# A change to a kernel

A Trainium2 kernel in Tile. Each change is traced through the code before it is run; then its result is given, and at the end why.

## The inputs

From the reference program:

~~~python
D_MODEL = 1024
BATCH = 1
SEQ = 512
DEPTH = 1
PLE_DIM = 256
HEAD_DIM = 64
D_CONF = 3 * D_MODEL // 8
D_SHORT = 3 * D_MODEL // 8
D_POOL = D_MODEL - D_CONF - D_SHORT
D_IN = 2 * D_CONF + 3 * D_SHORT + D_POOL
IN_SPLITS = tuple(int(v) for v in np.cumsum([D_CONF, D_CONF, D_SHORT, D_SHORT, D_SHORT]))
CONF_KERNEL = 31
SHORT_KERNEL = 3
POOL_WINDOWS = (2, 4, 8, 16)
N_POOL_GROUPS = len(POOL_WINDOWS)
POOL_GROUP = D_POOL // N_POOL_GROUPS
N_EXPERTS = 32
TOP_K = 4
D_EXPERT = D_MODEL
SWIGLU_LIMIT = 7.0
SWIGLU_ALPHA = 1.702
MOE_BLOCK = 128
LN_EPS = 1e-5
DEEPNORM_ALPHA = float((2 * DEPTH) ** 0.25)
DEEPNORM_BETA = float((8 * DEPTH) ** -0.25)
ATTN_WIDTH = D_MODEL // 2
ATTN_HEADS = 8
ATTN_HEAD_DIM = ATTN_WIDTH // ATTN_HEADS
DILATED_PAIRS = ((128, 1), (512, 4), (2048, 16))
ATTN_BLOCK = 128
ROPE_THETA = 10000.0
HGRN_WIDTH = D_MODEL - ATTN_WIDTH
HGRN_EXPAND = 128
HGRN_HEADS = HGRN_WIDTH // HGRN_EXPAND
HGRN_CHUNK = 16
NORM_EPS = 1e-6
def setup_inputs(seed=0):
    out = dict(first_inputs(seed))
    for name, value in second_inputs(seed + 1).items():
        if name != "x":
            out[name + "_2"] = value
    return out
def setup_inputs(seed=0):
    import zlib
    import numpy as np
    out = dict(_drawn_inputs(seed))
    spreads = {}
    factors = {'conv_a_b': 2.698,
     'ln_a_b': 3.908,
     'router_b': 2.71,
     'b_gate_up': 7.932,
     'b_down': 5.238,
     'norm1_w_2': 4.296,
     'hgrn_norm_w_2': 6.846,
     'norm2_w_2': 13.47,
     'final_norm_w_2': 7.444}
    for name, (base, spread) in spreads.items():
        noise = np.random.default_rng([zlib.crc32(name.encode()), seed]).standard_normal(out[name].shape)
        drawn = base * np.exp(spread * noise) if base else spread * noise
        out[name] = __import__('jax').numpy.asarray(drawn.astype(out[name].dtype))
    for name, factor in factors.items():
        out[name] = (out[name] * factor).astype(out[name].dtype)
    return out
~~~

## The kernel

This version passes the check below. Parts that the changes do not touch are left out, as marked.

~~~python
from contextlib import ExitStack
import numpy as np
import concourse.bass as bass
import concourse.tile as tile
from concourse import mybir
from concourse.bass import ds
from concourse._compat import with_exitstack
F32 = mybir.dt.float32
F32R = mybir.dt.float32r
I32 = mybir.dt.int32
U32 = mybir.dt.uint32
AF = mybir.ActivationFunctionType
ALU = mybir.AluOpType
AX = mybir.AxisListType
PSUM = bass.MemoryType.PSUM
DRAM = bass.MemoryType.DRAM
ENG = mybir.EngineType
T = 512
D = 1024
NE = 32
CAP, CAPS, NL = 96, 64, 14
XB = 32
# ... lines 23 to 25 left out
BIG = 4096.0
# ... lines 27 to 29 left out
C_ID, C_TRI, C_ONE, C_SLOT, C_E, C_TOK, C_NTR, C_INVW, C_FIX, C_J = (
    0, 128, 256, 384, 640, 672, 676, 677, 679, 711)
C_KEY, C_MOD, C_HALF, C_CAP = 743, 775, 807, 809
NC1 = 810
C_AC, C_AM, C_COS, C_SIN, C_HM = 0, 512, 1024, 1152, 1280
NC2 = C_HM + 7 * 128
def constants():
    p = np.arange(128)
    c = np.zeros((128, NC1), np.float32)
    c[:, C_ID:C_ID + 128] = np.eye(128)
    c[:, C_TRI:C_TRI + 128] = p[:, None] < p[None, :]
    c[:, C_ONE:C_ONE + 128] = 1.0
# ... lines 42 to 52 stand in the diff
    for t in range(2):
        for g in range(2):
            w = 2 ** (2 * t + g + 1)
            r = slice(64 * g, 64 * g + 64)
            c[r, C_INVW + t] = 1.0 / w
            c[r, C_FIX + 16 * t:C_FIX + 16 * t + 16] = w / np.minimum(np.arange(1, 17), w)
    c[:, C_J:C_J + XB] = np.arange(XB)
    d = np.zeros((128, NC2), np.float32)
    s = np.arange(512)
    delta = p[:, None] + 384 - s[None, :]
    cnt = ((delta >= 0) & (delta <= 128)).astype(np.float32)
    cnt += (delta >= 0) & (delta % 4 == 0)
    cnt += (delta >= 0) & (delta % 16 == 0)
    d[:, C_AC:C_AC + 512] = cnt
    d[:, C_AM:C_AM + 512] = np.where(cnt > 0, 0.0, -3.0e38)
# ... lines 68 to 71 left out
    ss, tt = p[:, None], p[None, :]
# ... lines 73 to 77 left out
def prepare(i):
# ... lines 79 to 92 left out
    lb = a["lb_logits_2"]
# ... lines 94 to 118 left out
class Stream:
    def __init__(self, nc, places, parts):
        self.nc, self.free, self.hls, self.ahead = nc, list(places), parts, len(parts) - 1
        self.plan, self.units, self.raw, self.parts = [], [], {}, {}
        self.nl = self.ns = self.pos = self.nh = 0
        self.half, self.hold, self.done = None, False, None
    def add(self, pieces, dest=None):
        i = 0
        for ap, shape in pieces:
            rows = 1024 // shape[-1]
            for r in range(0, shape[0] if len(shape) == 2 else 1, rows):
                n = 1 if len(shape) == 1 else min(rows, shape[0] - r)
                self.plan.append((ap, shape) if len(shape) == 1 else (ap[:, r:r + n], (n, shape[1])))
                self.units.append((n * shape[-1], dest and dest[i]))
                i += 1
    def loads(self, queue=None):
        while not self.hold and self.nl < len(self.plan) and self.free:
            ap, shape = self.plan[self.nl]
            place = self.free.pop(0)
            t = place[:, :int(np.prod(shape))]
            self.raw[self.nl] = (t, place)
            if len(shape) == 2:
                t = t.rearrange("p (a b) -> p a b", a=shape[0])
            (queue or self.nc.sync).dma_start(t, ap)
            self.nl += 1
# ... lines 144 to 169 left out
    def get(self, held=0):
        i = self.pos
        self.loads()
        end = min(len(self.units), max(i + 1, i + 1 + self.ahead - held))
        while self.ns < end:
            self._lo()
            self._hi()
        self._lo()
        self.pos += 1
        return self.parts.pop(i)
class Chunks:
    def __init__(self, nc):
        self.nc, self.free, self.plan, self.raw = nc, [], [], {}
        self.nl = self.pos = 0
        self.limit, self.hold = 0, False
        self.tail, self.last = 0, ()
    def give(self, *places):
        self.free += places
        self.loads()
    def loads(self):
        while not self.hold and self.nl < min(self.limit, len(self.plan)):
            ok = [i for i, (n, p) in enumerate(self.free) if self.nl < len(self.plan) - self.tail or n in self.last]
            if not ok:
                return
            self.raw[self.nl] = place = self.free.pop(ok[0])
            self.nc.sync.dma_start(place[1], self.plan[self.nl]())
            self.nl += 1
    def get(self):
        self.loads()
        self.pos += 1
        return self.raw[self.pos - 1][1]
    def release(self, n):
        for i in sorted(self.raw)[:n]:
            self.free.append(self.raw.pop(i))
        self.loads()
@with_exitstack
def kernel_body(ctx: ExitStack, tc: tile.TileContext, h, out, dbg=None):
    nc = tc.nc
    V, S, P, G = nc.vector, nc.scalar, nc.tensor, nc.gpsimd
    stt, tt, ts = V.scalar_tensor_tensor, V.tensor_tensor, V.tensor_scalar
    act = S.activation
    ctx.enter_context(tc.manual_schedule())
    keep = ctx.enter_context(tc.tile_pool(name="keep", bufs=1))
    dram = ctx.enter_context(tc.tile_pool(name="dram", bufs=1, space=DRAM))
    psum = ctx.enter_context(tc.tile_pool(name="psum", bufs=1, space=PSUM))
    L = lambda f, *a: (lambda: f(*a))
    def bank(tag="mm", bufs=6):
        return psum.tile([128, 512], F32, tag=tag, bufs=bufs, name=tag)
    def tbank():
        return bank("tr", 2)
    def mm3(o, a, b, start, stop):
        P.matmul(o, a[0], b[0], start=start, stop=False)
        P.matmul(o, a[0], b[1], start=False, stop=False)
        P.matmul(o, a[1], b[0], start=False, stop=stop)
    def split(hi, lo, src):
        S.copy(hi, src)
        tt(lo, src, hi, op=ALU.subtract)
    def show(name, ap):
        if dbg is not None and name in dbg:
            G.dma_start(dbg[name], ap)
    hd = dram.tile([640, D], F32, name="hd")
    acc = dram.tile([640, D], F32, name="acc")
    pcol = keep.tile([128, NPC], F32, name="pcol")
    cst = keep.tile([128, NC1], F32, name="cst")
    ident = cst[:, C_ID:C_ID + 128]
    ones = cst[:, C_ONE:C_ONE + 128]
    sm = keep.tile([128, 128], F32, name="sm")
    eps = keep.tile([128, 2], F32, name="eps")
    lbc = keep.tile([128, 12], F32, name="lbc")
    eps2 = keep.tile([128, 1], F32, name="eps2")
    l0, l1 = pcol[:, PC_L0:PC_L0 + 4], pcol[:, PC_L1:PC_L1 + 4]
    lm, lb, om = lbc[:, 0:4], lbc[:, 4:8], lbc[:, 8:12]
# ... lines 242 to 244 left out
    kw = [keep.tile([128, 2048], F32, name=f"kw{i}") for i in range(2)]
    made = {}
    def kh(i, when):
        if (i, when) not in made:
            made[i, when] = keep.tile([128, 2, 1024], F32R, tag=f"kh{i}", name="kh")
# ... lines 250 to 252 left out
    zz = {}
    def new_zz(shape=(4, 576)):
        zz[0] = keep.tile([128, *shape], F32, tag="zz", name="zz")
        return zz[0]
# ... lines 257 to 260 left out
        return keep.tile([128, 576], dt, tag=f"z{i}", name=f"z{i}")[:p, :n]
    def rstd(o, var, e, scale=1.0):
        act(out=o, in_=var, func=AF.Sqrt, bias=eps[:, e:e + 1], scale=scale)
        V.reciprocal(out=o, in_=o)
# ... lines 265 to 267 left out
    def plan_cols(c0, dest=(None, None)):
# ... lines 269 to 272 left out
    with ExitStack() as first:
        ring = first.enter_context(tc.tile_pool(name="ring", bufs=1))
        work = first.enter_context(tc.tile_pool(name="work", bufs=1))
        btp = first.enter_context(tc.tile_pool(name="btp", bufs=1))
        btab = btp.tile([128, 1024], F32R, name="btab")
        posm = btp.tile([128, 4, NE], F32, name="posm")
        R = btp.tile([128, 4, NE, 3], F32, name="R")
        sel = btp.tile([128, 6, NE], F32R, name="sel")
        rt = btp.tile([128, 192], F32, name="rt")
        ids = btp.tile([1, NE], I32, name="ids")
        tiny = btp.tile([128, 256], F32, name="tiny")
        exi = btp.tile([128, 2 * XB], I32, name="exi")
        off = btp.tile([128, XB], F32, name="off")
        rw_ = [ring.tile([128, 2048], F32, name=f"rw{i}") for i in range(4)]
        rh = ring.tile([128, 2, 1024], F32R, tag="rh", name="rh")
        whole = {("k", i): w for i, w in enumerate(kw)} | {("r", i): w for i, w in enumerate(rw_)}
        parts_ = {n: halves(w) for n, w in whole.items()}
        st = Stream(nc, [p for n in (("k", 0), ("r", 0), ("k", 1), ("r", 1), ("r", 2), ("r", 3)) for p in parts_[n]],
                    [L(kh, i, 1) for i in range(5)] + [lambda: two(rh)])
        mo = Chunks(nc)
        def slot(tag, shape, dt=F32, name=None):
            return (keep if tag in ("y4", "y5", "y6", "y7") else work).tile(shape, dt, tag=tag, name=name or tag)
        zw = work.tile([128, 4, 576], F32, tag="zw", name="zw")
        new_zz()
        def zs(i, n=512, dt=F32, p=128):
            if i >= 8:
                return zk(i, n, dt, p)
            if i >= 4:
                return zw[:p, i - 4, :n]
            return work.tile([128, 576], dt, tag=f"z{i}", name=f"z{i}")[:p, :n]
# ... lines 303 to 317 left out
        plan_x(3)
        for j in range(2, 17, 2):
            n = min(2, 17 - j)
            st.add([(h["w_in"][:, j:j + n].rearrange("p j k c -> p j (k c)"), (n, 1024))])
        for n in range(2):
            for k in range(2):
                st.add([(h["w_out"][:, 4 * k:4 * k + 4, 512 * n:512 * n + 512], (4, 512))])
        wg = h["ple_w_gate"].rearrange("(k p) c -> p k c", p=128)
        wp = h["ple_w_proj"].rearrange("(k p) c -> p k c", p=128)
# ... lines 327 to 343 stand in the diff
        def plan_gu(i):
            for k in range(8):
                mo.plan.append(lambda k=k: h["w_gate_up"][expert(i), 128 * k:128 * k + 128].rearrange("a p c -> (a p) c"))
        def plan_d(i):
            for k in range(4):
                mo.plan.append(lambda k=k: h["w_down"][expert(i), k].rearrange("a p c -> (a p) c"))
        for i in range(NE):
            plan_gu(i)
# ... lines 352 to 359 stand in the diff
                a = halves(w)
                if n not in given and all(any(x is y for y in st.free) for x in parts_[n]):
                    given.add(n)
                    mo.give((n, w))
        st.done = spare
        st.loads()
        pair, wpair = [bank(), bank()], {}
        def project_pair(j, q):
            w = wpair[j, q // 2]
            for k in (2 * q, 2 * q + 1):
                c = 128 * (k % 4)
                mm3(pair[j], [p[:, c:c + 128] for p in w], (xh[k // 4][:, k % 4], xl[k // 4][:, k % 4]), k == 0, k == 7)
        wpair[0, 0] = st.get()
        st.get()
# ... lines 374 to 540 left out
        tt(ca[2], ca[2], pcv[1], op=ALU.add)
# ... lines 542 to 576 left out
        for hf in range(2):
# ... lines 578 to 585 left out
        hTh = [slot(f"s{j}", [128, 4, T], F32R) for j in range(2)]
        hTl = [slot(f"s{2 + j}", [128, 4, T], F32R) for j in range(2)]
# ... lines 588 to 610 left out
        def sums_start(t):
            for hf in range(2):
                r = hh[t, hf]
                act(out=r, in_=r, func=AF.Copy, scale=ALPHA)
                G.dma_start(acc[128 * t:128 * t + 128, 512 * hf:512 * hf + 512], r)
# ... lines 616 to 627 left out
        rw = zs(12)
# ... lines 629 to 660 left out
        bd = slot("y4", [3 * NE, D], F32R)
# ... lines 662 to 668 left out
        def split_biases():
            b2 = bts.rearrange("p a b -> p (a b)")
            S.copy(btab, b2)
            for r in (1, 3):
                q = slice(32 * r, 32 * r + 32)
                tt(btab[q], b2[q], btab[q], op=ALU.subtract)
        og = [None] * 4
        def gate0(t):
            og[t] = bank()
            for kk in range(8):
                c, k = kk // 4, kk % 4
                mm3(og[t], (hTh[c][:, k, 128 * t:128 * t + 128], hTl[c][:, k, 128 * t:128 * t + 128]),
                    [q[:, 512 * (k % 2):512 * (k % 2) + 512] for q in wg_[kk // 2]], kk == 0, kk == 7)
        wg_ += [st.get(3), st.get(3)]
        ln_b(2)
        gate0(0)
        gate0(1)
        sums_start(0)
        ln_a(3)
        ln_c(2)
# ... lines 689 to 701 stand in the diff
        hot = zs(13)
# ... lines 703 to 711 stand in the diff
        mi = scr[:, 32:64].bitcast(U32).rearrange("p (t k) -> p t k", t=4)
# ... lines 713 to 815 stand in the diff
            ts(nb, over, 0.0, None, op0=ALU.is_gt)
            for b in range(1, 5):
                stt(nb, over, float(CAP * b), nb, op0=ALU.is_gt, op1=ALU.add)
        def extra_b():
            o = tbank()
            P.matmul(o[0:NE, 0:1], cst[0:NE, C_TRI:C_TRI + NE], nb, start=True, stop=True)
            tt(ends, o[0:NE, 0:1], nb, op=ALU.add)
            ts(le, cst[0:NE, C_J:C_J + XB], ends, None, op0=ALU.is_ge)
        def extra_c():
            o = tbank()
            P.matmul(o[:, 0:XB], ones[0:NE], le, start=True, stop=True)
            P.matmul(o[:, XB:2 * XB], nb.to_broadcast([NE, 128]), le, start=True, stop=True)
            P.matmul(o[:, 2 * XB:2 * XB + 1], ones[0:NE], nb, start=True, stop=True)
            ts(exi[:, 0:XB], o[:, 0:XB], float(NE - 1), None, op0=ALU.min)
# ... lines 830 to 850 stand in the diff
            if i >= NE - 2:
                onehot[i] = o
            q = tbank()
            for j in range(2 if large(i) else 1):
                for t in range(4):
                    P.matmul(q[:, 4 * j:4 * j + 3], o[:, t, 128 * j:128 * j + 128], R[:, t, place[i]], start=t == 0, stop=t == 3)
            hots[i] = q
        def find_x(o, r):
            q = tbank()
            for t in range(4):
                P.matmul(q[:CAP, 0:3], o[:, t], r[:, t], start=(t == 0), stop=(t == 3))
            hots[-1] = q
        def find_c(i):
            q = hots.pop(i)
            two_ = i >= 0 and large(i)
# ... lines 866 to 874 left out
            ts(a[:p, 0:1], q[:p, 2:3], -1.0, cst[:p, C_NTR:C_NTR + 1], op0=ALU.add, op1=ALU.mult)
            tt(x[:p], a[:p, 0:1], q[:p, 0:1], op=ALU.add)
            idx[i], gate[i], gate2[i] = x, a[:, 2:3], a[:, 3:4]
        bsel = {}
        def pick(i):
            r = place[i]
            bsel[i] = t = btp.tile([128, 320], F32R, tag="bs", bufs=2, name="bs")
            S.copy(t[:, 0:128].rearrange("p (a b) -> p a b", a=2), sel[:, 2:4, r:r + 1].to_broadcast([128, 2, 64]))
            if large(i):
                S.copy(t[:, 128:320].rearrange("p (a b) -> p a b", a=6), sel[:, :, r:r + 1].to_broadcast([128, 6, 32]))
        def gather(i):
            n = CAP if i < 0 or large(i) else CAPS
            x = slot(("y5" if i == 0 else "y4") if i >= 0 else "y0", [128, D])
# ... lines 888 to 927 stand in the diff
            o = [bank() for _ in range(2 + b)]
            up[i] = o
            s_ = bsel.pop(i)
            for g in range(2):
                P.matmul(o[g], s_[:, 0:128], btab[:, 512 * g:512 * g + 512], start=True, stop=False)
            if b:
                for g in range(2):
                    P.matmul(o[2], s_[:, 128 + 64 * g:256 + 64 * g], btab[:, 512 * g:512 * g + 512],
                             start=g == 0, stop=False)
            w, n0 = [], 4 if b else 1
            for c in range(8):
                w.append(mo.get())
                for f in pre.get(c, ()):
                    f()
                for g in range(2):
                    for hf in range(2):
                        c0 = 1024 * g + 512 * hf
                        P.matmul(o[g][64 * hf:64 * hf + 64], x[:, c, 0:CAPS], w[c][:, c0:c0 + 512], start=False, stop=c == 7)
                if (c + 1) % n0 == 0:
                    if b:
                        for k in range(c + 1 - n0, c + 1):
                            for j in range(4):
                                c0 = 1024 * (j < 2) + 512 * (j % 2)
# ... lines 951 to 956 left out
        def swiglu(pg, pu, z, gate):
            g, u, s = z
            ts(g, pg, 7.0, None, op0=ALU.min)
            act(out=s, in_=g, func=AF.Sigmoid, scale=1.702)
            ts(u, pu, 7.0, -7.0, op0=ALU.min, op1=ALU.max)
            stt(u, u, 1.0, g, op0=ALU.add, op1=ALU.mult)
            if gate is None:
                tt(u, u, s, op=ALU.mult)
            else:
                stt(u, u, gate, s, op0=ALU.mult, op1=ALU.mult)
            return u
        def activate(i):
            o = up.pop(i)
            acts[i] = [swiglu(o[0], o[1], [zs(j) for j in range(3)], gate[i])]
            if large(i):
                q = slice(64, 128)
                acts[i].append(swiglu(o[2][q], o[2][0:64], [zs(j)[q] for j in (3, 12, 13)], gate2[i][q]))
        def turn(i):
            n = CAP if large(i) else CAPS
            x = XT[i % 2] = slot(f"y{i % 2}", [128, 8, n])
            m = 512 // n // 4 * 4
            for g in range(0, 8, m):
                q = tbank()[:, 0:m * n].rearrange("p (c s) -> p c s", c=m)
                for c in range(m):
                    P.transpose(q[:, c], X[i][:n, 128 * (g + c):128 * (g + c) + 128], ident[:n, :n])
                S.copy(x[:, g:g + m], q)
# ... lines 983 to 997 left out
        def down(i, pre={}, post={}):
# ... lines 999 to 1002 left out
            for c in range(4):
# ... lines 1004 to 1006 left out
                for k in (2 * c, 2 * c + 1):
                    hf, q = divmod(k, 4)
                    for n in range(2):
                        c0 = D * (k % 2) + 512 * n
                        P.matmul(o[0][64 * n:64 * n + 64], a[:, q, 64 * hf:64 * hf + 64], w[c][:, c0:c0 + 512],
                                 start=k == 0, stop=k == 7)
                if (c + 1) % n0 == 0:
# ... lines 1014 to 1019 left out
                    mo.release(n0)
                for f in post.get(c, ()):
                    f()
        def finish(i):
            o = downs.pop(i)
            y = slot("y5", [128, D])
            n = CAPS
            for j in range(2):
                S.copy(y[0:CAPS, 512 * j:512 * j + 512], o[0][64 * j:64 * j + 64])
            if large(i):
                n = CAP
                t = zs(12, p=64)
                S.copy(t, o[1][64:128])
                for j in range(2):
                    r = slice(32 * j, 32 * j + 32)
# ... lines 1035 to 1120 stand in the diff
            for i, n in enumerate(names):
                G.dma_start(row["six"][2 * i:2 * i + 2], h[n].rearrange("a (b c) -> (a b) c", b=2))
        def spread_rows():
            new_zz()
            for i, n in enumerate(names):
                for hf in range(2):
                    j = 2 * i + hf
                    o = tbank()
                    P.matmul(o, ident[0:6, j:j + 1].to_broadcast([6, 128]), row["six"], start=True, stop=True)
                    row[n, hf] = zk(8 + j)
                    S.copy(row[n, hf], o)
        for i in range(NE):
            pre, post = {0: [], 1: []}, {2: [], 4: [], 5: []}
            if i > 1:
# ... lines 1135 to 1140 stand in the diff
                post[5].append(L(find_c, i + 2))
            if i == NE - 1:
# ... lines 1143 to 1155 stand in the diff
            r = slice(64 * (e % 2), 64 * (e % 2) + 64)
            q = tbank()
            for t in range(4):
                P.transpose(q[:, 128 * t:128 * t + 128], onehot[e][:, t, 0:128], ident)
            S.copy(HT[r], q[r].rearrange("p (t s) -> p t s", t=4))
        def load_sums():
            for t in range(4):
                rest.append(keep.tile([128, D], F32, tag=f"y{4 + t}", name="rest"))
                G.dma_start(rest[t], acc[128 * t:128 * t + 128])
        def finish_parts(e):
            o = downs.pop(e)[0]
            p = slice(64 * (e % 2), 64 * (e % 2) + 64)
            for n in range(2):
                c, r = slice(512 * n, 512 * n + 512), slice(64 * n, 64 * n + 64)
                S.copy(ys[p, 0, c], o[r])
# ... lines 1171 to 1181 left out
        down(NE - 2, pre={0: [L(activate, NE - 1)], 1: [L(act, eps2, eps[:, 0:1], AF.Sqrt), load_sums]},
             post={0: [spread_rows], 2: [L(turn_act, NE - 1)],
                   3: [L(turn_hot, NE - 2), L(turn_hot, NE - 1), ahead]})
        down(NE - 1, pre={0: [L(finish_parts, NE - 2)]},
             post={0: [L(add_rest, 0), L(add_rest, 1), ahead], 1: [L(add_rest, 2), L(add_rest, 3), ahead],
# ... lines 1187 to 1192 left out
    st = st2
# ... lines 1194 to 1196 left out
    for c0 in (0, 512, 1024, 3072):
# ... lines 1198 to 1211 left out
    def turn_tokens(src, dst_hi, dst_lo, t, second=True):
        c = slice(128 * t, 128 * t + 128)
        todo = []
        for hf in range(2):
# ... lines 1216 to 1234 left out
    with tc.tile_pool(name="mix", bufs=1) as mx_:
# ... lines 1236 to 1616 left out
        gs = {}
# ... lines 1618 to 1643 left out
        for hf in range(2):
# ... lines 1645 to 1684 left out
~~~

## The check

Each version is built for the chip and then run in the instruction-level simulator with its race detector on. The run must end, and the outputs must be finite and agree with the reference within bounds. A version can fail by a data race, a semaphore race, a deadlock, NaN or inf, wrong values, a read of memory that it has not written, or a refusal by the build. The simulator fills memory that was never written with NaN and refuses most reads of bytes that still belong to an earlier tile. Tile gives a tile its slot at its first write; tiles of one tag take their slots in the order in which the code first writes them, while other ready work may be reordered; a deadlock over slots is found when the kernel is built.

## Change 1, to the kernel above

~~~diff
--- before.py
+++ after.py
@@ -42,11 +42,11 @@
     c[:, C_SLOT:C_SLOT + 128] = p[None, :] % 64
     c[:, C_SLOT + 128:C_SLOT + 256] = np.where(p < 96, p, p - 32)[None, :]
     c[:, C_KEY:C_KEY + 32] = 31 - np.arange(32)
-    c[:, C_KEY], c[:, C_KEY + 1] = 2 * BIG * 64, BIG * 64
+    c[:, C_KEY] = BIG * 64
     c[:, C_MOD:C_MOD + 32] = p[:, None] % 32 == np.arange(32)[None, :]
     c[:, C_HALF] = p < 64
     c[:, C_HALF + 1] = p >= 64
-    c[:, C_CAP] = np.where(p < NL, CAP, CAPS)
+    c[:, C_CAP] = np.where((p > 0) & (p < NL), CAP, CAPS)
     c[:, C_E:C_E + 32] = np.arange(32)
     c[:, C_TOK:C_TOK + 4] = p[:, None] + 128 * np.arange(4)
     c[:, C_NTR] = -(512.0 + p)
@@ -327,17 +327,19 @@
         for n in range(2):
             for k in range(2):
                 st.add([(wg[:, 4 * k:4 * k + 4, 512 * n:512 * n + 512], (4, 512))])
-            st.add([(wp[:, :, 512 * n:512 * n + 512], (2, 512))])
-        place = [0, 1]
-        big, small = list(range(2, NL)), list(range(NL, NE))
-        for kind in (0, 1, 0, 1, 0) * 5 + (1, 0, 1, 0, 0):
+            for m in range(2 - 2 * n):
+                st.add([(wp[:, :, 512 * m:512 * m + 512], (2, 512))])
+        place = [0]
+        big, small = list(range(1, NL)), list(range(NL, NE))
+        for kind in (1, 0) * 3 + (1, 0, 1, 0, 0) * 5:
             place.append((big if kind else small).pop(0))
-        assert sorted(place) == list(range(NE)) and not any(r < NL for r in place[-2:])
+        large = lambda i: 0 < place[i] < NL
+        assert sorted(place) == list(range(NE)) and not any(large(i) for i in (NE - 2, NE - 1))
         reg = {}
         def expert(i):
             r = place[i]
-            if r < 2:
-                return ds(r, 1)
+            if r == 0:
+                return ds(0, 1)
             if r not in reg:
                 reg[r] = nc.values_load(ids[0:1, r:r + 1], engines=[ENG.SP], min_val=0, max_val=NE - 1)
             return ds(reg[r], 1)
@@ -352,8 +354,8 @@
             if i:
                 plan_d(i - 1)
         plan_d(NE - 1)
-        mo.limit = 20
-        mo.tail, mo.last = 8, {("r", i) for i in range(4)} | {"rh", "zw", "s1", "s3"}
+        mo.limit = 8
+        mo.tail, mo.last = 0, {("r", i) for i in range(4)} | {"rh", "zw", "s1", "s3"}
         given = set()
         def spare():
             for n, w in whole.items():
@@ -689,13 +691,17 @@
         rstd(bns(3)[:, 14:15], bns(3)[:, 13:14], 0)
         ln_b(3)
         sums_start(1)
-        mo.give(("zw", work.tile([128, 2304], F32, tag="zw", name="zw2")[:, 0:2048]))
+        zw2 = work.tile([128, 2304], F32, tag="zw", name="zw2")
         gate0(2)
         ln_c(3)
         split(ph, pl, pT)
         S.copy(bd, bd3)
         tt(bd[64:96], bd3[64:96], bd[64:96], op=ALU.subtract)
         lgp = router()
+        split_biases()
+        tt(lm, l0, l1, op=ALU.max)
+        tt(lb, l0, lm, op=ALU.subtract)
+        tt(om, l1, lm, op=ALU.subtract)
         gate0(3)
         lg = tiny[:, 96:224].rearrange("p (t e) -> p t e", t=4)
         lp = lgp[:, 0:256].rearrange("p (t e) -> p t e", t=4)
@@ -703,9 +709,7 @@
         scr = zs(12)
         lr = scr[:, 0:128].rearrange("p (t e) -> p t e", t=4)
         S.copy(lr, lp[:, :, 32:64])
-        sums_start(2)
-        sums_start(3)
-        mo.give(("zz", new_zz((2304,))[:, 0:2048]))
+        act(out=lbc[:, 4:12], in_=lbc[:, 4:12], func=AF.Exp)
         tt(lg, lp[:, :, 0:32], lr, op=ALU.add)
         tt(lg, lg, rbt[:, None, :].to_broadcast([128, 4, 32]), op=ALU.add)
         mx = scr[:, 0:32].rearrange("p (t k) -> p t k", t=4)
@@ -713,103 +717,114 @@
         mf = scr[:, 64:80].rearrange("p (t k) -> p t k", t=4)
         ge = scr[:, 80:96].rearrange("p (t k) -> p t k", t=4)
         gs = scr[:, 96:100]
+        pos0, gat0 = scr[:, 176:180], scr[:, 160:176].rearrange("p (t k) -> p t k", t=4)
+        Mc = scr[:, 384:512].rearrange("p (t e) -> p t e", t=4)
+        Mt = scr[:, 128:160]
         for t in range(4):
             V.max(out=mx[:, t], in_=lg[:, t])
             V.max_index(out=mi[:, t], in_max=mx[:, t], in_values=lg[:, t])
         V.tensor_copy(mf, mi[:, :, 0:4])
         tt(ge, mx[:, :, 0:4], mx[:, :, 0:1].to_broadcast([128, 4, 4]), op=ALU.subtract)
         act(out=ge, in_=ge, func=AF.Exp)
-        tt(lm, l0, l1, op=ALU.max)
-        tt(lb, l0, lm, op=ALU.subtract)
-        tt(om, l1, lm, op=ALU.subtract)
-        act(out=lbc[:, 4:12], in_=lbc[:, 4:12], func=AF.Exp)
         sg0 = []
         for t in range(4):
             sg0.append(zs(t))
             act(out=sg0[t], in_=og[t], func=AF.Sigmoid)
-        tt(lm, lb, om, op=ALU.add)
-        V.reciprocal(out=lm, in_=lm)
-        tt(lb, lb, lm, op=ALU.mult)
-        ts(om, lb, -1.0, 1.0, op0=ALU.mult, op1=ALU.add)
-        V.tensor_reduce(out=gs, in_=ge, axis=AX.X, op=ALU.add)
-        V.reciprocal(out=gs, in_=gs)
-        tt(ge, ge, gs[:, :, None].to_broadcast([128, 4, 4]), op=ALU.mult)
+        sums_start(2)
+        sums_start(3)
         hot4 = hot.rearrange("p (t k e) -> p t k e", t=4, k=4)
         iota_e = cst[:, C_E:C_E + 32]
         tt(hot4, mf[:, :, :, None].to_broadcast([128, 4, 4, 32]),
            iota_e[:, None, None, :].to_broadcast([128, 4, 4, 32]), op=ALU.is_equal)
-        wp0 = st.get(3)
         M = tiny[:, 96:224].rearrange("p (t e) -> p t e", t=4)
         gat = scr[:, 256:384].rearrange("p (t e) -> p t e", t=4)
+        V.tensor_reduce(out=M, in_=hot4.rearrange("p t k e -> p t e k"), axis=AX.X, op=ALU.add)
+        def earlier():
+            for t in range(3):
+                tt(Mc[:, t + 1], Mc[:, t], M[:, t], op=ALU.add)
+            tt(Mt, Mc[:, 3], M[:, 3], op=ALU.add)
+        V.memset(Mc[:, 0], 0.0)
+        earlier()
         cnt = tbank()
-        V.tensor_reduce(out=M, in_=hot4.rearrange("p t k e -> p t e k"), axis=AX.X, op=ALU.add)
-        for t in range(4):
-            P.matmul(cnt[:, 0:NE], ones, M[:, t], start=t == 0, stop=t == 3)
-        big_ = slot("y2", [128, 2, 512])
-        gh = big_[:, 0].rearrange("p (t k e) -> p t k e", t=4, k=4)
-        tt(gh, hot4, ge[:, :, :, None].to_broadcast([128, 4, 4, 32]), op=ALU.mult)
-        V.tensor_reduce(out=gat, in_=gh.rearrange("p t k e -> p t e k"), axis=AX.X, op=ALU.add)
-        g3 = slot("y0", [128, 4, 96], F32R)
-        for i in range(3):
-            if i != 1:
-                S.copy(g3[:, :, 32 * i:32 * i + 32], gat)
-        tt(g3[:, :, 32:64], gat, g3[:, :, 0:32], op=ALU.subtract)
+        P.matmul(cnt[:, 0:4], cst[:, C_TRI:C_TRI + 128], M[:, :, 0], start=True, stop=False)
+        P.matmul(cnt[:, 0:4], ones, Mc[:, :, 0], start=False, stop=True)
+        P.matmul(cnt[:, 32:64], ones, Mt, start=True, stop=True)
+        V.tensor_reduce(out=gs, in_=ge, axis=AX.X, op=ALU.add)
+        V.reciprocal(out=gs, in_=gs)
+        tt(ge, ge, gs[:, :, None].to_broadcast([128, 4, 4]), op=ALU.mult)
+        tt(gat0, hot4[:, :, :, 0], ge, op=ALU.mult)
+        V.tensor_reduce(out=R[:, :, 0, 1], in_=gat0, axis=AX.X, op=ALU.add)
+        ts(pos0, M[:, :, 0], -BIG, BIG, op0=ALU.mult, op1=ALU.add)
+        tt(pos0, pos0, cnt[:, 0:4], op=ALU.add)
+        gh = zw2[:, 0:512].rearrange("p (t k e) -> p t k e", t=4, k=4)
+        wide = zw2[:, 1024:2048]
+        def gates():
+            tt(gh, hot4, ge[:, :, :, None].to_broadcast([128, 4, 4, 32]), op=ALU.mult)
+            V.tensor_reduce(out=gat, in_=gh.rearrange("p t k e -> p t e k"), axis=AX.X, op=ALU.add)
+            g3 = slot("y0", [128, 4, 96], F32R)
+            for i in range(3):
+                if i != 1:
+                    S.copy(g3[:, :, 32 * i:32 * i + 32], gat)
+            tt(g3[:, :, 32:64], gat, g3[:, :, 0:32], op=ALU.subtract)
+            return g3
         key, rank, rcol = rt[:, 0:32], rt[:, 32:64], rt[:, 64:65]
         perm = rt[:, 96:128]
         rk = rt[:, 128:144].rearrange("p (t k) -> p t k", t=4)
-        wide = slot("y3", [128, 1024])
         def rank_a():
-            stt(key, cnt[:, 0:NE], 64.0, cst[:, C_KEY:C_KEY + NE], op0=ALU.mult, op1=ALU.add)
+            stt(key, cnt[:, 32:64], 64.0, cst[:, C_KEY:C_KEY + NE], op0=ALU.mult, op1=ALU.add)
             w3 = wide.rearrange("p (e f) -> p e f", e=32)
             tt(w3, key[:, None, :].to_broadcast([128, 32, 32]), key[:, :, None].to_broadcast([128, 32, 32]), op=ALU.is_gt)
             V.tensor_reduce(out=rank, in_=w3, axis=AX.X, op=ALU.add)
-            h2 = big_[:, 1].rearrange("p (a e) -> p a e", e=32)
+            h2 = zw2[:, 512:1024].rearrange("p (a e) -> p a e", e=32)
             tt(h2, hot.rearrange("p (a e) -> p a e", e=32), rank[:, None, :].to_broadcast([128, 16, 32]), op=ALU.mult)
             V.tensor_reduce(out=rt[:, 128:144], in_=h2, axis=AX.X, op=ALU.add)
             tt(hot4, rk[:, :, :, None].to_broadcast([128, 4, 4, 32]),
                iota_e[:, None, None, :].to_broadcast([128, 4, 4, 32]), op=ALU.is_equal)
             V.tensor_reduce(out=M, in_=hot4.rearrange("p t k e -> p t e k"), axis=AX.X, op=ALU.add)
+            earlier()
+            stt(perm, rank, 1.0, cst[:, C_MOD:C_MOD + NE], op0=ALU.mult, op1=ALU.mult, accum_out=rcol)
+            ts(perm, iota_e, rcol, None, op0=ALU.is_equal)
             ts(posm, M, -BIG, BIG, op0=ALU.mult, op1=ALU.add)
         def rank_b():
             tt(gh, hot4, ge[:, :, :, None].to_broadcast([128, 4, 4, 32]), op=ALU.mult)
             V.tensor_reduce(out=R[:, :, :, 1], in_=gh.rearrange("p t k e -> p t e k"), axis=AX.X, op=ALU.add)
-            stt(perm, rank, 1.0, cst[:, C_MOD:C_MOD + NE], op0=ALU.mult, op1=ALU.mult, accum_out=rcol)
-            ts(perm, iota_e, rcol, None, op0=ALU.is_equal)
             for i in range(6):
                 if i in (2, 3):
                     ts(sel[:, i], perm, cst[:, C_HALF + i - 2:C_HALF + i - 1], None, op0=ALU.mult)
                 else:
                     ts(sel[:, i], perm, 0.0, None, op0=ALU.mult)
-        def ple_gate(o, ks):
-            for kk in ks:
-                st.hold = kk >= 6
-                if kk % 2 == 0:
-                    w = st.get()
-                c, k = kk // 4, kk % 4
-                for t in range(4):
-                    mm3(o[t], (hTh[c][:, k, 128 * t:128 * t + 128], hTl[c][:, k, 128 * t:128 * t + 128]),
-                        [q[:, 512 * (k % 2):512 * (k % 2) + 512] for q in w], kk == 0, kk == 7)
-            sg = []
-            if 7 not in ks:
-                return
-            for t in range(4):
-                s = zs(t)
-                act(out=s, in_=o[t], func=AF.Sigmoid)
-                sg.append(s)
-            return sg
-        def ple_proj(hf, sg, w, ts_=range(4)):
+            tt(lm, lb, om, op=ALU.add)
+            V.reciprocal(out=lm, in_=lm)
+            tt(lb, lb, lm, op=ALU.mult)
+            ts(om, lb, -1.0, 1.0, op0=ALU.mult, op1=ALU.add)
+        def ple_proj(w, ts_, to):
             for t in ts_:
                 o = bank()
                 for k in range(2):
                     mm3(o, (ph[:, k, 128 * t:128 * t + 128], pl[:, k, 128 * t:128 * t + 128]),
                         [q[:, 512 * k:512 * k + 512] for q in w], k == 0, k == 1)
-                tt(sg[t], sg[t], o, op=ALU.mult)
-        def ple_sum(hf, sg, gT, ts_=range(4)):
-            for t in ts_:
-                b = bank()
-                P.matmul(b, gT[:, 128 * t:128 * t + 128], bd[:, 512 * hf:512 * hf + 512], start=True, stop=True)
-                tt(sg[t], sg[t], b, op=ALU.add)
-                G.dma_start(acc[128 * t:128 * t + 128, 512 * hf:512 * hf + 512], sg[t], accum_op=ALU.add)
+                to(t, o)
+        def ple_bias(hf, t):
+            b = bank()
+            P.matmul(b, gT[:, 128 * t:128 * t + 128], bd[:, 512 * hf:512 * hf + 512], start=True, stop=True)
+            c = acc[128 * t:128 * t + 128, 512 * hf:512 * hf + 512]
+            if hf == 0:
+                tt(sg0[t], sg0[t], b, op=ALU.add)
+                G.dma_start(c, sg0[t], accum_op=ALU.add)
+            else:
+                z = zs(t)
+                S.copy(z, b)
+                G.dma_start(c, z, accum_op=ALU.add)
+        wg1 = []
+        def gate1(t):
+            o, s_ = bank(), zs(12)
+            for kk in range(8):
+                c, k = kk // 4, kk % 4
+                mm3(o, (hTh[c][:, k, 128 * t:128 * t + 128], hTl[c][:, k, 128 * t:128 * t + 128]),
+                    [q[:, 512 * (k % 2):512 * (k % 2) + 512] for q in wg1[kk // 2]], kk == 0, kk == 7)
+            act(out=s_, in_=o, func=AF.Sigmoid)
+            tt(s_, s_, proj1[:, t], op=ALU.mult)
+            G.dma_start(acc[128 * t:128 * t + 128, 512:1024], s_, accum_op=ALU.add)
         nb, ends, le, over = tiny[0:NE, 0:1], tiny[0:NE, 1:2], tiny[0:NE, 32:64], tiny[0:NE, 2:3]
         def extra_a(c):
             tt(over, c, cst[0:NE, C_CAP:C_CAP + 1], op=ALU.subtract)
@@ -830,21 +845,17 @@
             tt(off, cst[:, C_J:C_J + XB], o[:, XB:2 * XB], op=ALU.subtract)
             ts(off, off, 1.0, float(CAP), op0=ALU.add, op1=ALU.mult)
             fewer = rt[:, 160:160 + XB]
-            ts(fewer, o[:, 0:XB], float(NL), float(CAPS - CAP), op0=ALU.is_ge, op1=ALU.mult)
-            tt(off, off, fewer, op=ALU.add)
+            for lim, op in ((float(NL), ALU.is_ge), (1.0, ALU.is_lt)):
+                ts(fewer, o[:, 0:XB], lim, float(CAPS - CAP), op0=op, op1=ALU.mult)
+                tt(off, off, fewer, op=ALU.add)
             V.tensor_copy(exi[:, XB:XB + 1], o[:, 2 * XB:2 * XB + 1])
-        def ple_end(hf, sg, gT):
-            w = st.get()
-            for t in range(4):
-                ple_proj(hf, sg, w, [t])
-                ple_sum(hf, sg, gT, [t])
         X, idx, gate, gate2, hots, onehot = {}, {}, {}, {}, {}, {}
-        large = lambda i: place[i] < NL
-        def find_a(i):
+        def find_a(i, pos=None):
             n = 256 if large(i) else 128
             o = slot(f"y{2 + i % 2}", [128, 4, 256])
             for t in range(4):
-                ts(o[:, t, 0:n], cst[:, C_SLOT:C_SLOT + n], posm[:, t, place[i]:place[i] + 1], None, op0=ALU.is_equal)
+                ts(o[:, t, 0:n], cst[:, C_SLOT:C_SLOT + n],
+                   posm[:, t, place[i]:place[i] + 1] if pos is None else pos[:, t:t + 1], None, op0=ALU.is_equal)
             hots[i] = o
         def find_b(i):
             o = hots.pop(i)
@@ -888,40 +899,45 @@
             G.indirect_dma_start(out=x[:n], out_offset=None, in_=hd[:, :],
                                  in_offset=bass.IndirectOffsetOnAxis(ap=idx[i][:n, 0:1], axis=0))
             X[i] = x
-        ple_proj(0, sg0, wp0)
+        wp0, wp1 = st.get(5), st.get(5)
+        proj1 = new_zz((2304,))[:, 0:2048].rearrange("p (t c) -> p t c", t=4)
+        find_a(0, pos0)
+        to0 = lambda t, o: tt(sg0[t], sg0[t], o, op=ALU.mult)
+        to1 = lambda t, o: S.copy(proj1[:, t], o)
+        find_b(0)
+        find_c(0)
+        gather(0)
+        g3 = gates()
         rank_a()
+        ple_proj(wp0, range(4), to0)
         gq = tbank()
         for t in range(4):
             P.transpose(gq[:96, 128 * t:128 * t + 128], g3[:, t].bitcast(F32), ident)
-        og1 = [bank() for _ in range(4)]
-        ple_gate(og1, range(2))
+        gT = slot("y3", [96, 512], F32R)
+        S.copy(gT, gq[:96])
+        ple_proj(wp1, range(2), to1)
+        pp = tbank()
+        P.matmul(pp[:, 0:128], cst[:, C_TRI:C_TRI + 128], tiny[:, 96:224], start=True, stop=False)
+        P.matmul(pp[:, 0:128], ones, scr[:, 384:512], start=False, stop=True)
+        P.matmul(pp[0:NE, 128:129], Mt, ones[:, 0:1], start=True, stop=True)
+        P.matmul(pp[0:1, 132:164], cst[0:NE, C_TOK:C_TOK + 1], perm[0:NE], start=True, stop=True)
+        tt(posm, posm, pp[:, 0:128].rearrange("p (t e) -> p t e", t=4), op=ALU.add)
+        V.tensor_copy(ids, pp[0:1, 132:164])
+        ple_proj(wp1, range(2, 4), to1)
+        mo.limit = 12 * NE
+        gates_at = {(st.nh + j) % 6 for j in range(4)}
+        kh_of = lambda i: (f"kh{i}", keep.tile([128, 2048], F32, tag=f"kh{i}", name="kw"))
+        mo.give(*[kh_of(i) for i in range(5) if i not in gates_at])
+        assert 5 in gates_at
+        for t in range(4):
+            ple_bias(0, t)
+        for t in range(4):
+            ple_bias(1, t)
         rank_b()
-        gT = zs(12, 512, F32R, 96)
-        S.copy(gT, gq[:96])
+        mo.give(("zw", zw2[:, 0:2048]))
+        extra_a(pp[0:NE, 128:129])
         show("gT", gT)
-        ple_sum(0, sg0, gT, [0, 1])
-        split_biases()
-        pp = tbank()
-        for t in range(4):
-            for j in range(t + 1):
-                P.matmul(pp[:, 32 * t:32 * t + 32], ones if j < t else cst[:, C_TRI:C_TRI + 128], M[:, j],
-                         start=(j == 0), stop=(j == t))
-        for j in range(4):
-            P.matmul(pp[0:NE, 128:129], M[:, j], ones[:, 0:1], start=(j == 0), stop=(j == 3))
-        tt(posm, posm, pp[:, 0:128].rearrange("p (t e) -> p t e", t=4), op=ALU.add)
-        P.matmul(pp[0:1, 132:164], cst[0:NE, C_TOK:C_TOK + 1], perm[0:NE], start=True, stop=True)
-        V.tensor_copy(ids, pp[0:1, 132:164])
-        find_a(0)
-        extra_a(pp[0:NE, 128:129])
-        ple_gate(og1, [2, 3])
-        extra_b()
-        find_b(0)
-        find_c(0)
-        gather(0)
         show("posm", posm)
-        ple_sum(0, sg0, gT, [2, 3])
-        extra_c()
-        find_a(1)
         up = {}
         def gate_up(i, pre={}, post={}):
             x, r, b = XT[i % 2], place[i], large(i)
@@ -1035,86 +1051,75 @@
                     tt(y[CAPS:CAP, 512 * j:512 * j + 512], o[1][r], t[r], op=ALU.add)
             G.indirect_dma_start(out=acc[:, :], out_offset=bass.IndirectOffsetOnAxis(ap=idx[i][:n, 0:1], axis=0),
                                  in_=y[:n], in_offset=None, compute_op=ALU.add)
-        ple_gate(og1, [4, 5])
-        find_b(1)
-        find_c(1)
-        sg1 = ple_gate(og1, [6, 7])
-        st.hold = mo.hold = True
-        nx = nc.values_load(exi[0:1, XB:XB + 1], min_val=0, max_val=XB)
-        with tc.For_i(0, nx, 1) as j:
-            rv = nc.values_load(exi[0:1, ds(j, 1)], engines=[ENG.SP, ENG.DVE], min_val=0, max_val=NE - 1)
-            ev = nc.values_load(ids[0:1, ds(rv, 1)], engines=[ENG.SP], min_val=0, max_val=NE - 1)
-            one = work.tile([128, 1], F32, tag="of", name="of")
-            V.tensor_copy(one, off[:, ds(j, 1)])
-            pos = work.tile([128, 4, 1], F32, tag="gb", name="pos")
-            V.tensor_copy(pos, posm[:, :, ds(rv, 1)])
-            rl = work.tile([128, 4, 1, 3], F32, tag="gc", name="rl")
-            V.tensor_copy(rl, R[:, :, ds(rv, 1), :])
-            ts(pos, pos, one, None, op0=ALU.subtract)
-            o = slot("y1", [128, 4, CAP])
-            for t in range(4):
-                ts(o[:, t], cst[:, C_SLOT + 128:C_SLOT + 128 + CAP], pos[:, t], None, op0=ALU.is_equal)
-            find_x(o, rl[:, :, 0])
-            find_c(-1)
-            gather(-1)
-            s3 = slot("s3", [128, 2048])
-            x32, a32 = [s3[:, 768 * i:768 * i + 768].rearrange("p (k s) -> p k s", k=8) for i in range(2)]
-            br = s3[0:1, 1536:2048]
-            def turn32(src, dst, n):
-                for g in range(0, n, 4):
-                    q = tbank().rearrange("p (c s) -> p c s", c=4)
-                    for c in range(4):
-                        P.transpose(q[:, c, :CAP], src[:CAP, 128 * (g + c):128 * (g + c) + 128], ident[:CAP, :CAP])
-                    V.tensor_copy(dst[:, g:g + 4], q[:, :, :CAP])
-            def load_gu(k, c0):
-                t = slot("s1", [128, 4, 512])
-                src = h["w_gate_up"][ds(ev, 1)].rearrange("a (k p) c -> p (a k) c", p=128)
-                nc.sync.dma_start(t, src[:, 4 * k:4 * k + 4, c0:c0 + 512])
-                return t
-            def load_d(k, c0):
-                t = slot("s1", [128, 4, 512])
-                for q in range(2):
-                    src = h["w_down"][ds(ev, 1), 2 * k + q].rearrange("a p (j c) -> p (a j) c", j=2)
-                    nc.sync.dma_start(t[:, 2 * q:2 * q + 2], src[:, :, c0:c0 + 512])
-                return t
-            turn32(X[-1], x32, 8)
-            z = [slot(f"y{j}", [128, 2, 512]) for j in range(2)]
-            z3 = [z[j // 2][:CAP, j % 2] for j in range(3)]
-            for hf in range(2):
-                o = [bank(), bank()]
-                for g in range(2):
-                    c0 = 1024 * g + 512 * hf
-                    nc.sync.dma_start(br, h["b_gate_up"][ds(ev, 1), c0:c0 + 512])
-                    P.matmul(o[g][:CAP], ones[0:1, 0:CAP], br, start=True, stop=False)
+        XT, AT = {}, {}
+        pick(0)
+        turn(0)
+        def overflow():
+            st.hold = mo.hold = True
+            nx = nc.values_load(exi[0:1, XB:XB + 1], min_val=0, max_val=XB)
+            with tc.For_i(0, nx, 1) as j:
+                rv = nc.values_load(exi[0:1, ds(j, 1)], engines=[ENG.SP, ENG.DVE], min_val=0, max_val=NE - 1)
+                ev = nc.values_load(ids[0:1, ds(rv, 1)], engines=[ENG.SP], min_val=0, max_val=NE - 1)
+                one = work.tile([128, 1], F32, tag="of", name="of")
+                V.tensor_copy(one, off[:, ds(j, 1)])
+                pos = work.tile([128, 4, 1], F32, tag="gb", name="pos")
+                V.tensor_copy(pos, posm[:, :, ds(rv, 1)])
+                rl = work.tile([128, 4, 1, 3], F32, tag="gc", name="rl")
+                V.tensor_copy(rl, R[:, :, ds(rv, 1), :])
+                ts(pos, pos, one, None, op0=ALU.subtract)
+                xa, xb = slot("s0", [128, 2048]), slot("s2", [128, 2048])
+                o = xb[:, 512:512 + 4 * CAP].rearrange("p (t s) -> p t s", t=4)
+                for t in range(4):
+                    ts(o[:, t], cst[:, C_SLOT + 128:C_SLOT + 128 + CAP], pos[:, t], None, op0=ALU.is_equal)
+                find_x(o, rl[:, :, 0])
+                find_c(-1)
+                xr, yx = xa[:, 0:1024], xb[:, 1024:2048]
+                G.indirect_dma_start(out=xr[:CAP], out_offset=None, in_=hd[:, :],
+                                     in_offset=bass.IndirectOffsetOnAxis(ap=idx[-1][:CAP, 0:1], axis=0))
+                s3 = slot("s3", [128, 2048])
+                x32, a32 = [s3[:, 768 * i:768 * i + 768].rearrange("p (k s) -> p k s", k=8) for i in range(2)]
+                br = s3[0:1, 1536:2048]
+                def turn32(src, dst, n):
+                    for g in range(0, n, 4):
+                        q = tbank().rearrange("p (c s) -> p c s", c=4)
+                        for c in range(4):
+                            P.transpose(q[:, c, :CAP], src[:CAP, 128 * (g + c):128 * (g + c) + 128], ident[:CAP, :CAP])
+                        V.tensor_copy(dst[:, g:g + 4], q[:, :, :CAP])
+                def load_gu(k, c0):
+                    t = slot("s1", [128, 4, 512])
+                    src = h["w_gate_up"][ds(ev, 1)].rearrange("a (k p) c -> p (a k) c", p=128)
+                    nc.sync.dma_start(t, src[:, 4 * k:4 * k + 4, c0:c0 + 512])
+                    return t
+                def load_d(k, c0):
+                    t = slot("s1", [128, 4, 512])
+                    for q in range(2):
+                        src = h["w_down"][ds(ev, 1), 2 * k + q].rearrange("a p (j c) -> p (a j) c", j=2)
+                        nc.sync.dma_start(t[:, 2 * q:2 * q + 2], src[:, :, c0:c0 + 512])
+                    return t
+                turn32(xr, x32, 8)
+                z3 = [xa[:CAP, 1024:1536], xa[:CAP, 1536:2048], xb[:CAP, 0:512]]
+                for hf in range(2):
+                    o = [tbank(), tbank()]
+                    for g in range(2):
+                        c0 = 1024 * g + 512 * hf
+                        nc.sync.dma_start(br, h["b_gate_up"][ds(ev, 1), c0:c0 + 512])
+                        P.matmul(o[g][:CAP], ones[0:1, 0:CAP], br, start=True, stop=False)
+                        for k in range(8):
+                            if k % 4 == 0:
+                                w = load_gu(k // 4, c0)
+                            P.matmul(o[g][:CAP], x32[:, k], w[:, k % 4], start=False, stop=k == 7)
+                    turn32(swiglu(o[0][:CAP], o[1][:CAP], z3, gate[-1][:CAP]), a32[:, 4 * hf:4 * hf + 4], 4)
+                dn = [tbank(), tbank()]
+                for n in range(2):
                     for k in range(8):
                         if k % 4 == 0:
-                            w = load_gu(k // 4, c0)
-                        P.matmul(o[g][:CAP], x32[:, k], w[:, k % 4], start=False, stop=k == 7)
-                turn32(swiglu(o[0][:CAP], o[1][:CAP], z3, gate[-1][:CAP]), a32[:, 4 * hf:4 * hf + 4], 4)
-            dn = [tbank(), tbank()]
-            for n in range(2):
-                for k in range(8):
-                    if k % 4 == 0:
-                        w = load_d(k // 4, 512 * n)
-                    P.matmul(dn[n][:CAP], a32[:, k], w[:, k % 4], start=k == 0, stop=k == 7)
-            yx = slot("s1", [128, D])
-            for n in range(2):
-                S.copy(yx[:CAP, 512 * n:512 * n + 512], dn[n][:CAP])
-            G.indirect_dma_start(out=acc[:, :], out_offset=bass.IndirectOffsetOnAxis(ap=idx[-1][:CAP, 0:1], axis=0),
-                                 in_=yx[:CAP], in_offset=None, compute_op=ALU.add)
-        pick(0)
-        pick(1)
-        mo.hold = False
-        for i in range(4):
-            mo.give((f"s{i}", slot(f"s{i}", [128, 2048])))
-        XT, AT = {}, {}
-        turn(0)
-        ple_end(1, sg1, gT)
-        mo.give(*[(f"kh{i}", keep.tile([128, 2048], F32, tag=f"kh{i}", name="kw")) for i in range(5)],
-                ("rh", ring.tile([128, 2048], F32, tag="rh", name="rw")))
-        mo.limit = 12 * NE
-        mo.loads()
-        gather(1)
+                            w = load_d(k // 4, 512 * n)
+                        P.matmul(dn[n][:CAP], a32[:, k], w[:, k % 4], start=k == 0, stop=k == 7)
+                for n in range(2):
+                    S.copy(yx[:CAP, 512 * n:512 * n + 512], dn[n][:CAP])
+                G.indirect_dma_start(out=acc[:, :], out_offset=bass.IndirectOffsetOnAxis(ap=idx[-1][:CAP, 0:1], axis=0),
+                                     in_=yx[:CAP], in_offset=None, compute_op=ALU.add)
+            st.hold = mo.hold = False
         names = ("ln2_g", "ln2_b", "norm1_w_2")
         def load_rows():
             row["six"] = zs(3, p=6)
@@ -1135,6 +1140,14 @@
                 pre[0].append(L(finish, i - 2))
             if i:
                 post[2].append(L(turn_act, i - 1))
+            if i == 0:
+                get1 = lambda: wg1.append(st.get(5))
+                pre[0] += [L(find_a, 1), L(pick, 1)]
+                post[0] = [L(find_b, 1), extra_b]
+                post[1] = [L(find_c, 1), L(gather, 1), extra_c, get1]
+                post[2].append(get1)
+                post[3] = [get1]
+                post[4].append(get1)
             if i + 2 < NE:
                 pre[1] += [L(find_a, i + 2), L(pick, i + 2)]
                 post[4].append(L(find_b, i + 2))
@@ -1143,13 +1156,21 @@
                 pre[0].append(load_rows)
                 pre[3] = [L(st2.loads, G)]
             gate_up(i, pre, post)
+            if i in (0, 2, 4, 6):
+                activate(i)
+                gate1(i // 2)
             if i == 0:
-                activate(0)
                 turn(1)
                 gather(2)
             elif i < NE - 1:
-                down(i - 1, pre={0: [L(activate, i)]},
+                down(i - 1, pre={0: [] if i in (2, 4, 6) else [L(activate, i)]},
                      post={1: [L(turn, i + 1)], 2: [L(gather, i + 2)] if i + 2 < NE else []})
+            if i == 6:
+                overflow()
+                mo.give(*[kh_of(j) for j in range(5) if j in gates_at],
+                        ("rh", ring.tile([128, 2048], F32, tag="rh", name="rw")),
+                        ("zz", new_zz((2304,))[:, 0:2048]),
+                        *[(f"s{j}", slot(f"s{j}", [128, 2048])) for j in range(4)])
         HT = slot("y0", [128, 4, 128], F32R)
         ys = slot("s0", [128, 2, D], F32R)
         def turn_hot(e):
~~~

### Trace

1. The diff, hunk by hunk.
 - Constants: `C_KEY` pins only expert 0; `C_CAP` gives rank 0 the small size 64.
 - Plan: both `wp` units now stand before the second four gate units. `place` is rebuilt and `large` excludes rank 0. `mo.limit` goes 20 to 8, `mo.tail` 8 to 0.
 - Router: `zw2` (tag `zw`) becomes scratch; `Mc`, `Mt`, `gat0`, `pos0` are columns of `scr` (tag `z12`).
 - PLE: `proj1` takes tag `zz`; `gate1` uses an `mm` bank and `zs(12)`.
 - `extra_c` has a second `fewer` pass; `find_a` takes `pos`.
 - Start: expert 0 is located early, and two `kh` places and `zw` are given to `mo`.
 - The overflow loop becomes `overflow()`, on s0 to s3 and `tr` banks.
 - Main loop: `get1`, `gate1` at i = 0, 2, 4, 6, `overflow()` at 6, then the remaining places are given.

2. `place`: `(1, 0) * 3` takes 3 big and 3 small; `(1, 0, 1, 0, 0) * 5` takes 10 and 15. Totals are 13 of 13 and 18 of 18, and with place 0 that makes 32. The last two are small, so the assert holds. Key 262144 exceeds 64*512+31, so expert 0 has rank 0 and `ds(0, 1)` is right.

3. Is `pos0` the position within expert 0? `C_TRI` counts earlier tokens of the same tile, and `ones` times `Mc` adds whole earlier tiles. `cnt[:, 32:64]` opens with start=True after the first group has ended; start clears bits, not data, so columns 0:4 survive. `Mt` = `Mc[:, 3] + M[:, 3]` is the full sum over tiles. In `scr`, the ranges 80:96, 96:100, 128:160, 160:176, 176:180, 256:384 and 384:512 are disjoint. Values are right.

4. `posm` after ranking: `earlier()` reruns with the permuted `M`, and `Mc[:, 0]` still holds the memset zero. `pp` columns 0:128 are the exclusive prefix, 128 the count per rank, 132:164 the ids. `perm` is built in `rank_a`, ahead of that matmul. R column 1 of rank 0 is written before `find_b(0)`, and `rank_b` later writes the same value. Closed.

5. Does `gate1` overwrite live data in `z12`? A large expert's second activation sits in `zs(12)`. Places of i = 0, 2, 4, 6 are 0, 14, 15, 16, all small. The activation of odd i-1 is consumed by `turn_act` in `post[2]` of `gate_up(i)`, which precedes `gate1`. `scr` is last read by `rank_b` and the `pp` matmuls. Clean.

6. Stream parts: `st.get(5)` has ahead 5, so it splits nothing beyond the current unit. The four gate units take four of six parts. `assert 5 in gates_at` leaves two `kh` places. The unit total that decides the assert lies partly in lines left out; no verdict rests on it. The two given tiles follow the last `wp1` read in program order.

7. PSUM in `overflow()`: gate and up take both `tr` banks; `swiglu` reads both before `turn32` opens another. `hots` from outside is empty, since `find_c(8)` ran in `post[5]` of `gate_up(6)`. `downs[5]` keeps `mm` banks, which the loop never uses. No cycle. The scratch pieces of `xa` and `xb` are disjoint: `o` is 512:896, `yx` 1024:2048, `z3[2]` 0:512.

8. `extra_c`: 96(j+1-start), plus -32 when rank is at least 14, plus -32 when rank is below 1, where start is the first extra block of the rank. The first extra block starts at 64 for rank 0. Agrees with `C_CAP`.

9. With `mo.tail` = 0, where do the last chunks land? The filter `self.nl < len(self.plan) - self.tail or n in self.last` is now always true, so places are taken first-in first-out. Places by the end of `gate_up(0)`: k0, k1, r0 to r3, `zw` and two `kh`, which is 9. Consumption at the end of i = 6 is seven `gate_up` (56) and six `down` (24), 80 chunks, all released. Chunks 80 to 88 are then loaded in the 9 places, assuming the unseen tail of `Stream` has offered every raw place.

10. The give at i = 6 appends three `kh`, `rh`, `zz`, s0, s1, s2, s3. They take chunks 89 to 97. Loads and releases are both in order, so chunk c uses position (c-80) mod 18, with positions 9 to 17 being kh, kh, kh, rh, zz, s0, s1, s2, s3. There are 384 chunks; `down(31)` owns 380 to 383. 380-80 = 300, mod 18 = 12: `rh`. Chunk 381 is at 13: `zz`. Chunk 382 is s0, chunk 383 is s1. In the old code `last` kept `zz` and s0 out of the final eight.

11. Who takes `zz` next? `down(NE - 2, ... post={0: [spread_rows], 2: [L(turn_act, NE - 1)]...` runs `new_zz()` and then `S.copy(row[n, hf], o)` through `zk(8)`. The body of `zk` is partly left out, but shape (4, 576) matches indices 8 to 11. The first write needs the old `zz` tile released. Its last reader is the TensorE matmul of `down(31)` at c = 1, on chunk 381. That matmul needs AT of expert 31 from `turn_act(31)`, which comes later, in `post[2]` of `down(30)`. TensorE and ScalarE each issue in program order here, since the kernel enters `tc.manual_schedule()`. The row copy sits on ScalarE waiting for a TensorE matmul; ahead of that matmul, `spread_rows` makes TensorE run six broadcasts through two `tr` banks, the third of which needs a bank freed by a stuck copy. That is a cycle regardless of the engine used by `turn_act`.

12. Second occurrence: `ys = slot("s0", ...)` is first written by `finish_parts(30)` in `pre[0]` of `down(31)`, and s0 holds chunk 382, read at c = 2. `add_rest(0)` stands at `post[0]`; its body is left out, so whether it reads `ys` on TensorE before c = 2 is a guess. If it does, likely the same circle.

13. Could rotation shift? A large expert releases four at a time but in order, so the cycle is unchanged. One place fewer would alter the residue; nine at i = 6 follows from six wholes, `zw` and the two `kh`.

14. Weighing: routing arithmetic, PSUM groups and scratch reuse hold. The riskiest change is `mo.tail` = 0. It puts a weight chunk of the last `down` into `zz`, whose next tile must be written one `down` earlier. The slot wait closes a cycle on every schedule, so the forecast is a deadlock that the build finds. The remaining doubt lies in the omitted lines of `zk` and `Stream`.

Verdict before the run: it deadlocks (chance of passing: 14 in 100).

### Result

The version deadlocked.

~~~text
DeadlockException: Deadlock detected!
Tile zz_7021 (needed by I-7024, InstTensorCopy from kernel.py::1136) is waiting for a slot of tag 'zz' (without tag= or offset=, a tile's tag is its name) of pool 'keep' (bufs=1); all of that tag's slots are held by zz_3110.
Tile tr_7028 (needed by I-7029, InstMatmult from kernel.py::1134) is waiting for a slot of tag 'tr' (without tag= or offset=, a tile's tag is its name) of pool 'psum' (bufs=2); all of that tag's slots are held by tr_7022, tr_7025.
If the tiles on a line above must be live at the same time, raise bufs= for their tag or give some of them another tag.
  line 1702, in kernel: with tile.TileContext(nc) as tc:
~~~

## Trying a fix

Step 11 found this. zz_7021 is the row tile whose first `S.copy` in `spread_rows` is I-7024; zz_3110 still serves chunk 381. tr_7022 and tr_7025 are the first two broadcasts, tr_7028 the third. The fault is `mo.tail` = 0; it must reserve the last eight.

~~~diff
--- before.py
+++ after.py
@@ -356,5 +356,5 @@
         plan_d(NE - 1)
         mo.limit = 8
-        mo.tail, mo.last = 0, {("r", i) for i in range(4)} | {"rh", "zw", "s1", "s3"}
+        mo.tail, mo.last = 8, {("r", i) for i in range(4)} | {"rh", "zw", "s1", "s3"}
         given = set()
         def spare():
~~~

Chunks 376 to 383 now go only to the eight named places, all of which are given. By the count of step 10, `zz` last holds chunk 363 and s0 chunk 364, both read before `down(30)`, so steps 11 and 12 close together. Order-based loads still find all earlier chunks released. No space is added. The main doubt is a race or wrong value that the build error hid, for instance around `overflow` or the accumulating DMAs. Chance of passing: 77 in 100.

The patched version gave wrong values.

~~~text
output 0 (1, 512, 1024): relative error 5.102e-02 (under 2e-2 is asked for); farthest at (0, 234, 11): 0.2578771114349365 for -7.612697601318359
~~~

### A second try, on top of the first

The slot deadlock is gone; the run now shows a fault that it hid. Output 0 is off by 5.102e-02, farthest at token 234, 0.26 for -7.61: a sparse error. `pre[3]` of `gate_up(31)` calls `st2.loads` while chunks 371 to 375 are loaded and unread. By step 10's count they sit at positions 3 to 7 of the nine early places, which include k0 and k1. The second stream likely loads into those same `kw` tiles, so in program order its DMA replaces weights before the matmuls read them: no slot wait, no race, wrong values for expert 31, whose rank 31 has the fewest tokens. The change's new order of places set it off. The repair loads after `gate_up(31)`; by then `mo.last` keeps every unread chunk out of `kw`.

~~~diff
--- before.py
+++ after.py
@@ -1155,5 +1155,4 @@
             if i == NE - 1:
                 pre[0].append(load_rows)
-                pre[3] = [L(st2.loads, G)]
             gate_up(i, pre, post)
             if i in (0, 2, 4, 6):
@@ -1201,5 +1200,5 @@
                 P.matmul(lasts[t, n], HT[:, t], ys[:, q, 512 * n:512 * n + 512], start=False, stop=q == 1)
         ahead = lambda: st2.prime(4)
-        down(NE - 2, pre={0: [L(activate, NE - 1)], 1: [L(act, eps2, eps[:, 0:1], AF.Sqrt), load_sums]},
+        down(NE - 2, pre={0: [L(activate, NE - 1), L(st2.loads, G)], 1: [L(act, eps2, eps[:, 0:1], AF.Sqrt), load_sums]},
              post={0: [spread_rows], 2: [L(turn_act, NE - 1)],
                    3: [L(turn_hot, NE - 2), L(turn_hot, NE - 1), ahead]})
~~~

At the new place chunks 0 to 375 have been read, and 376 to 383 lie in r0 to r3, `rh`, `zw`, s1 and s3, so loads into `kw` destroy nothing unread. They still precede `load_sums` and the first printed `ahead`, and the Pool queue waits only on matmuls already issued. No space is added. The doubt is that the places of `st2` are left out, so another source of the sparse error remains possible. Chance of passing: 79 in 100.

The patched version passed the check.

The pass confirms the two patches together, though not on a chip. The first run had shown the reserve clearing the deadlock alone. That `st2` loads into `kw`, and that only tokens of expert 31 were wrong, were guesses at left-out lines; the pass fits them. The patch cures both faults: the last eight chunks go to other places, and the loads of `st2` come after `gate_up(31)` in program order. It gives up `mo.tail` = 0.

## Why change 1 failed

The deadlock follows from the code: `zz` has one slot, its next tile needs the old one's last read, and both queues keep order. Before the change the reserve of eight protected it, since `mo.last` leaves out `zz` and s0.

The second fault has another rule. A given `kw` place is one lasting tile, so a load into it waits only for reads and writes that stand earlier in program order. A weight chunk still to be read there is replaced, and its matmul then waits properly for the wrong bytes. No slot changes hands, and waits order the two loads and the matmul, so neither the deadlock test nor the race detector objects. The reserve does not help, because it covers only chunks 376 to 383, while `gate_up(31)` reads 368 to 375. Before the change nothing printed guarded these lines; likely the old order of giving places kept `kw` clear of the unread chunks. That `st2` uses `kw` rests on left-out lines; the move of its loads alone turned wrong values into a pass.

On a chip. The build stops while the instructions are being ordered, so no program exists and nothing reaches a chip.

The trace in hindsight. The forecast of a deadlock was right, and by the real cause. Steps 9 to 11 decided it, and the first try's run, with the reserve restored, built. Step 9 assumed from left-out `Stream` lines that all raw places were offered, and step 11 relied on the partly omitted `zk`; the result fits both. Step 12's second circle on s0 guessed at `add_rest` and was never run, since the build stopped earlier and the reserve then kept s0 out of the last eight chunks. The `assert 5 in gates_at` of step 6 held. The trace stopped its count at the last `down` and did not ask where the chunks of `gate_up(31)` lie when `st2.loads` is called, so it missed the wrong values that the deadlock hid. The patched version passes with the routing, `extra_c` and `overflow` lines unchanged, which fits steps 2 to 5, 7 and 8.

To carry over. When a change alters the order in which a rotating pool hands out its places, compute where each of the last chunks lands. Check that, where a new tile of the same tag is first written ahead of that chunk's last read, nothing that this read needs waits in a queue behind that write. Check also that no other stream loads into the same bytes, in program order, between the chunk's load and that read.
